# A change to a kernel

A Trainium2 kernel in raw Bass. Each change is traced through the code before it is run; then its result is given, and at the end why.

## The inputs

From the reference program:

~~~python
D_MODEL = 1024
BATCH = 1
SEQ = 256
DEPTH = 2
GRID_W = 64
CTX_LEN = 256
N_MIXERS = 2
Q_BLOCK = 128
NORM_EPS = 1e-6
ROPE_THETA = 10000.0
N_MOD = 6
MLA_HEADS = 8
MLA_Q_RANK = 384
MLA_KV_RANK = 256
MLA_NOPE_DIM = 128
MLA_ROPE_DIM = 64
MLA_V_DIM = 128
GQA_HEADS = 8
GQA_KV_HEADS = 2
GQA_GROUP = GQA_HEADS // GQA_KV_HEADS
GQA_HEAD_DIM = 128
PEER_HEADS = 8
PEER_N_KEYS = 128
PEER_N_EXPERTS = PEER_N_KEYS * PEER_N_KEYS
PEER_KEY_DIM = 256
PEER_HALF_DIM = PEER_KEY_DIM // 2
PEER_TOPK = 16
PEER_CHUNK = 128
kernel_name = 'hybrid_mla_gqa_peer_dit'
_drawn_inputs = setup_inputs
def setup_inputs(seed: int = 0) -> dict:
    key = jax.random.key(seed)
    ks = jax.random.split(key, 64)
    counter = [0]
    def nrm(shape, scale):
        k = ks[counter[0]]
        counter[0] += 1
        return jax.random.normal(k, shape, jnp.float32) * scale
    def gain(n):
        return 1.0 + nrm((n,), 0.02)
    d = D_MODEL
    inp = {
        'x': nrm((BATCH, SEQ, d), 1.0),
        'c': nrm((BATCH, d), 1.0),
        'ctx': nrm((BATCH, CTX_LEN, d), 1.0),
        'c_ctx': nrm((d,), 1.0),
    }
    for i in range(DEPTH):
        pre = 'l%d_' % i
        inp[pre + 'ada_w'] = nrm((d, N_MOD * d), 0.5 * d ** -0.5)
        inp[pre + 'ada_b'] = nrm((N_MOD * d,), 0.01)
        inp[pre + 'norm_mix'] = gain(d)
        inp[pre + 'norm_ffn'] = gain(d)
        if i % N_MIXERS == 0:
            inp[pre + 'mla_w_in'] = nrm((d, MLA_Q_RANK + MLA_KV_RANK + MLA_ROPE_DIM), d ** -0.5)
            inp[pre + 'mla_q_norm'] = gain(MLA_Q_RANK)
            inp[pre + 'mla_w_uq'] = nrm((MLA_Q_RANK, MLA_HEADS * (MLA_NOPE_DIM + MLA_ROPE_DIM)), MLA_Q_RANK ** -0.5)
            inp[pre + 'mla_kv_norm'] = gain(MLA_KV_RANK)
            inp[pre + 'mla_w_ukv'] = nrm((MLA_KV_RANK, MLA_HEADS * (MLA_NOPE_DIM + MLA_V_DIM)), MLA_KV_RANK ** -0.5)
            inp[pre + 'mla_w_o'] = nrm((MLA_HEADS * MLA_V_DIM, d), (MLA_HEADS * MLA_V_DIM) ** -0.5)
        else:
            inp[pre + 'gqa_w_qkv'] = nrm((d, (GQA_HEADS + 2 * GQA_KV_HEADS) * GQA_HEAD_DIM), d ** -0.5)
            inp[pre + 'gqa_q_norm'] = gain(GQA_HEAD_DIM)
            inp[pre + 'gqa_k_norm'] = gain(GQA_HEAD_DIM)
            inp[pre + 'gqa_w_o'] = nrm((GQA_HEADS * GQA_HEAD_DIM, d), (GQA_HEADS * GQA_HEAD_DIM) ** -0.5)
        inp[pre + 'peer_w_query'] = nrm((d, PEER_HEADS * PEER_KEY_DIM), d ** -0.5)
        inp[pre + 'peer_k1'] = nrm((PEER_HEADS, PEER_N_KEYS, PEER_HALF_DIM), PEER_HALF_DIM ** -0.5)
        inp[pre + 'peer_k2'] = nrm((PEER_HEADS, PEER_N_KEYS, PEER_HALF_DIM), PEER_HALF_DIM ** -0.5)
        inp[pre + 'peer_u'] = nrm((PEER_N_EXPERTS, d), d ** -0.5)
        inp[pre + 'peer_v'] = nrm((PEER_N_EXPERTS, d), 1.0)
    inp['norm_out'] = gain(d)
    return inp
def setup_inputs(seed=0):
    import zlib
    import numpy as np
    out = dict(_drawn_inputs(seed))
    spreads = {}
    factors = {'l0_norm_mix': 4.983,
     'l0_mla_q_norm': 7.521,
     'l0_mla_kv_norm': 4.278,
     'l1_ada_b': 2.704,
     'l1_norm_mix': 8.0,
     'l1_gqa_q_norm': 8.0,
     'l1_gqa_k_norm': 8.0,
     'norm_out': 7.697,
     'l1_norm_ffn': 6.757}
    for name, (base, spread) in spreads.items():
        noise = np.random.default_rng([zlib.crc32(name.encode()), seed]).standard_normal(out[name].shape)
        drawn = base * np.exp(spread * noise) if base else spread * noise
        out[name] = __import__('jax').numpy.asarray(drawn.astype(out[name].dtype))
    for name, factor in factors.items():
        out[name] = (out[name] * factor).astype(out[name].dtype)
    return out
~~~

## The kernel

This version passes the check below. Parts that the changes do not touch are left out, as marked.

~~~python
import math
from contextlib import ExitStack
import numpy as np
import concourse.bass as bass
from concourse import mybir
F32, BF16, U32, I32 = mybir.dt.float32, mybir.dt.bfloat16, mybir.dt.uint32, mybir.dt.int32
ALU = mybir.AluOpType
ACT = mybir.ActivationFunctionType
AX = mybir.AxisListType
P = 128
D = 1024
KD = D // P
CTX, SEQ = 256, 256
TOK = CTX + SEQ
NC = TOK // P
CC = CTX // P
EPS = 1e-6
H = 8
NOPE, ROPE = 128, 64
QR, KVR = 384, 256
KQ, KKV = QR // P, KVR // P
HALF = 384
GKV = 2
NKEY = 128
TOPK = 16
MODW = 6 * D
LAYERS = 2
SH_A, SC_A, G_A, SH_F, SC_F, G_F = range(6)
LAT, CON = 0, 1
NEG = -3.0e38
# ... lines 31 to 38 stand in the diff
    def built(self, *args, **more):
        self.phase_sems = []
        build(self, *args, **more)
        self.nc.clear_and_free_semaphores(self.phase_sems)
        self.nc.all_engine_barrier()
    return built
class Kernel:
    def __init__(self, nc, dram, out):
        self.nc, self.dram, self.out = nc, dram, out
        self.names = 0
    def sem(self, name):
        self.names += 1
        handle = self.nc.alloc_semaphore(name=f"{name}_{self.names}")
        self.phase_sems.append(handle)
        return handle
    def lasting_sem(self, name):
        self.names += 1
        return self.ctx.enter_context(self.nc.semaphore(f"{name}_{self.names}"))
    def view(self, region, at, *shape, dtype=None):
        n = int(np.prod(shape))
        v = region[:, at:at + n]
        if dtype is not None:
            v = v.bitcast(dtype)
        if len(shape) == 2:
            v = v.rearrange("p (a b) -> p a b", a=shape[0])
        if len(shape) == 3:
            v = v.rearrange("p (a b c) -> p a b c", a=shape[0], b=shape[1])
        return v
    def build(self):
        nc = self.nc
        with ExitStack() as ctx:
# ... lines 70 to 72 left out
            self.x = sb("x", [P, NC, D])
            self.h = sb("h", [P, NC * D])
            self.hT = self.view(sb("hT", [P, KD * TOK]), 0, KD, TOK)
            self.arena = sb("arena", [P, RING * 2 * D])
            self.aux = sb("aux", [P, 7296])
            self.small = sb("small", [P, 384 + P])
            self.bank = [ctx.enter_context(nc.psum_tensor(f"bank{i}", [P, 512], F32)) for i in range(8)]
            self.loaded_x = self.lasting_sem("loaded_x")
            self.adaln()
# ... lines 82 to 155 stand in the diff
        bc = v(self.arena, 0, 4, D)
        hT = self.hT
        junk = v(self.aux, 0, D)
        ssq, var, std, rstd = (v(self.small, 64 + 4 * i, NC) for i in range(4))
        sem = self.sem
        bc_loaded, sq_done, mean_done, sqrt_done, rstd_done = (sem(n) for n in ("bc_loaded", "sq_done", "mean_done", "sqrt_done", "rstd_done"))
        scaled, h_ready, t_done, t_copied = sem("scaled"), sem("h_ready"), sem("t_done"), sem("t_copied")
        first, n = chunks[0], len(chunks)
        base = layer * MODW
# ... lines 165 to 170 stand in the diff
                        sp.dma_start(bc[:, 2 * kd + j, :], src.broadcast_to([P, D])).then_inc(bc_loaded, 16)
                if prefetch:
                    prefetch(sp)
            @block.scalar
            def _(act):
                act.wait_ge(self.loaded_x, 32)
                for i, c in enumerate(chunks):
                    if i:
                        act.wait_ge(sq_done, i)
                    nc.scalar.activation(junk, self.x[:, c, :], ACT.Square, accum_out=ssq[:, c:c + 1]).then_inc(sq_done, 1)
                act.wait_ge(mean_done, 1)
                nc.scalar.activation(std[:, first:], var[:, first:], ACT.Sqrt).then_inc(sqrt_done, 1)
                for i, c in enumerate(chunks):
                    for q in range(2):
                        act.wait_ge(t_done, 2 * i + q + 1)
                        nc.scalar.copy(hT[:, 4 * q:4 * q + 4, c * P:(c + 1) * P],
                                       self.bank[(2 * i + q) % 8][:].rearrange("p (a b) -> p a b", a=4)).then_inc(t_copied, 1)
            @block.vector
            def _(dve):
                dve.wait_ge(sq_done, n)
                nc.vector.tensor_scalar(var[:, first:], ssq[:, first:], 1.0 / D, EPS, ALU.mult, ALU.add).then_inc(mean_done, 1)
                dve.wait_ge(sqrt_done, 1)
                nc.vector.reciprocal(rstd[:, first:], std[:, first:]).then_inc(rstd_done, 1)
                dve.wait_ge(rstd_done, 1)
                dve.wait_ge(bc_loaded, 64)
                for i, c in enumerate(chunks):
                    hc = self.h[:, c * D:(c + 1) * D]
                    nc.vector.scalar_tensor_tensor(out=hc, in0=self.x[:, c, :], scalar=rstd[:, c:c + 1], in1=bc[:, 2 * kind(c), :],
                                                   op0=ALU.mult, op1=ALU.mult).then_inc(scaled, 1)
                    dve.wait_ge(scaled, i + 1)
                    nc.vector.tensor_tensor(hc, hc, bc[:, 2 * kind(c) + 1, :], ALU.add).then_inc(h_ready, 1)
            @block.tensor
            def _(pe):
                pe.wait_ge(self.loaded_x, 32)
                for i, c in enumerate(chunks):
                    pe.wait_ge(h_ready, i + 1)
                    for q in range(2):
                        for k in range(4):
                            kk = 4 * q + k
                            last = nc.tensor.transpose(self.bank[(2 * i + q) % 8][:, k * P:(k + 1) * P],
                                                       self.h[:, c * D + kk * P:c * D + (kk + 1) * P], self.ident[:])
                        last.then_inc(t_done, 1)
# ... lines 213 to 219 left out
        self.rope_cols = v(self.arena, 7168, TOK)
# ... lines 221 to 231 left out
    def mla_in(self):
        nc, v, sem = self.nc, self.view, self.sem
        hT, rr = self.hT, self.rope_rows
        cT = self.cT = v(self.arena, 8192, 6, TOK)
# ... lines 236 to 241 left out
        an_ready, kr_step, bank_free, t_done, t_copied = (sem(n) for n in ("an_ready", "kr_step", "bank_free", "t_done", "t_copied"))
        with nc.Block() as block:
            @block.tensor
            def _(pe):
                pe.wait_ge(self.w_in_loaded, 48)
                def project(c):
                    for half in range(2):
                        if c >= 2:
                            pe.wait_ge(bank_free, c - 1)
                        for k in range(KD):
                            last = nc.tensor.matmul(self.bank[2 * (c % 2) + half][:, 0:HALF], hT[:, k, c * P:(c + 1) * P],
                                                    self.w_in[:, k, half * HALF:(half + 1) * HALF], start=(k == 0), stop=(k == KD - 1))
                        last.then_inc(a_done, 1)
                def transposes(c):
# ... lines 256 to 258 left out
                    for j in range(6):
                        last = nc.tensor.transpose(self.bank[4 + j // 3][:, (j % 3) * P:(j % 3 + 1) * P], an[:, c % 2, j * P:(j + 1) * P], self.ident[:])
# ... lines 261 to 268 left out
            def _(act):
                for c in range(NC):
                    act.wait_ge(a_done, 2 * c + 2)
                    b = self.bank[2 * (c % 2)], self.bank[2 * (c % 2) + 1]
                    if c:
                        act.wait_ge(sq_done, 2 * c)
                    nc.scalar.activation(junk[:, 0:QR], b[0][:, 0:QR], ACT.Square, accum_out=ssq[:, c, 0:1]).then_inc(sq_done, 1)
                    nc.scalar.activation(junk[:, QR:QR + KVR], b[1][:, 0:KVR], ACT.Square, accum_out=ssq[:, c, 1:2]).then_inc(sq_done, 1)
                    act.wait_ge(mean_done, 2 * c + 2)
                    nc.scalar.activation(std[:, c, :], var[:, c, :], ACT.Sqrt).then_inc(sqrt_done, 1)
                    act.wait_ge(rstd_done, c + 1)
                    if c >= 2:
                        act.wait_ge(t_done, 2 * (c - 1))
                    nc.scalar.mul(an[:, c % 2, 0:QR], b[0][:, 0:QR], rstd[:, c, 0:1]).then_inc(an_ready_a, 1)
                    nc.scalar.mul(an[:, c % 2, QR:QR + KVR], b[1][:, 0:KVR], rstd[:, c, 1:2]).then_inc(an_ready_a, 1)
            @block.vector
            def _(dve):
                step = 0
                for c in range(NC):
                    b1 = self.bank[2 * (c % 2) + 1]
                    dve.wait_ge(sq_done, 2 * c + 2)
                    for j, width in enumerate((QR, KVR)):
                        nc.vector.tensor_scalar(var[:, c, j:j + 1], ssq[:, c, j:j + 1], 1.0 / width, EPS, ALU.mult, ALU.add).then_inc(mean_done, 1)
# ... lines 292 to 295 left out
                    dst = an[:, c % 2, QR + KVR:QR + KVR + ROPE]
                    nc.vector.tensor_tensor(kr[:, 0, 0:ROPE], b1[:, KVR:KVR + ROPE], rr[:, c, 0:ROPE], ALU.mult).then_inc(kr_step, 1)
                    nc.vector.tensor_tensor(kr[:, 1, 0:ROPE], b1[:, KVR + ROPE:KVR + 2 * ROPE], rr[:, c, ROPE:2 * ROPE], ALU.mult).then_inc(kr_step, 1)
                    dve.wait_ge(kr_step, step + 2)
                    nc.vector.tensor_tensor(dst, kr[:, 0, 0:ROPE], kr[:, 1, 0:ROPE], ALU.add).then_inc(kr_step, 1)
                    dve.wait_ge(kr_step, step + 3)
                    nc.vector.tensor_copy(an[:, c % 2, QR + KVR + ROPE:2 * HALF], dst).then_inc(kr_step, 1)
# ... lines 303 to 305 left out
                    dve.wait_ge(an_ready_a, 2 * c + 2)
                    dve.wait_ge(kr_step, step)
                    dve.sem_inc(an_ready, 1)
                    dve.sem_inc(bank_free, 1)
                    for j in range(6):
                        dve.wait_ge(t_done, 2 * c + j // 3 + 1)
                        src, dst = self.bank[4 + j // 3][:, (j % 3) * P:(j % 3 + 1) * P], cT[:, j, c * P:(c + 1) * P]
                        if j < 5:
# ... lines 314 to 320 stand in the diff
        OT = self.hT
# ... lines 322 to 328 stand in the diff
        S_BANK, T_BANK, O_BANK = (3, 4), (5, 6), 7
        lo, hi = chunks[0] * P, (chunks[-1] + 1) * P
        with nc.Block() as block:
            @block.sync
            def _(sp):
# ... lines 334 to 351 stand in the diff
                    for i, (q, k) in enumerate(terms):
                        last = nc.tensor.matmul(self.bank[S_BANK[u % 2]][:, 0:keys_of(c)], q, k, start=(i == 0), stop=(i == len(terms) - 1))
                    last.then_inc(s_done, 1)
                def transposes(u):
                    c = units[u][1]
                    pe.wait_ge(p_ready, u + 1)
                    if u >= 2:
                        pe.wait_ge(pt_copied, u - 1)
                    for t in range(keys_of(c) // P):
                        last = nc.tensor.transpose(self.bank[T_BANK[u % 2]][:, t * P:(t + 1) * P], probs[:, u % 2, t * P:(t + 1) * P], self.ident[:])
                    last.then_inc(pt_done, 1)
                def values(u):
                    hd, c = units[u]
                    pe.wait_ge(pt_copied, u + 1)
                    if u % nch == 0 and hd:
                        pe.wait_ge(o_copied, hd)
                    n = keys_of(c) // P
                    for t in range(n):
                        last = nc.tensor.matmul(self.bank[O_BANK][:, c * P:(c + 1) * P], v_rows(hd, t), pT[:, u % 2, t * P:(t + 1) * P],
                                                start=(t == 0), stop=(t == n - 1))
                    last.then_inc(pv_done, 1)
                if head_proj:
                    proj(0)
                for u in range(U + 2):
                    if u < U:
                        scores(u)
                        if head_proj and u % nch == 1 and units[u][0] + 1 < H:
                            proj(units[u][0] + 1)
                    if 1 <= u <= U:
# ... lines 381 to 386 stand in the diff
                    pre("act", act)
                def exps(u):
                    c = units[u][1]
                    act.wait_ge(mx_done, u + 1)
                    if u >= 2:
                        act.wait_ge(pt_done, u - 1)
                    nc.scalar.activation(probs[:, u % 2, 0:keys_of(c)], self.bank[S_BANK[u % 2]][:, 0:keys_of(c)], ACT.Exp,
                                         bias=nbias[:, u:u + 1], scale=scale, accum_out=rsum[:, u:u + 1]).then_inc(exp_done, 1)
                def copy_pt(u):
                    c = units[u][1]
                    act.wait_ge(pt_done, u + 1)
                    if u >= 2:
# ... lines 399 to 410 stand in the diff
            def _(dve):
                if pre:
                    pre("dve", dve)
                def maxima(u):
                    c = units[u][1]
                    dve.wait_ge(s_done, u + 1)
                    nc.vector.tensor_reduce(nmax[:, u:u + 1], self.bank[S_BANK[u % 2]][:, 0:keys_of(c)], AX.X, ALU.max, negate=True).then_inc(mx, 1)
                    dve.wait_ge(mx, u + 1)
                    nc.vector.tensor_scalar(nbias[:, u:u + 1], nmax[:, u:u + 1], scale, None, ALU.mult).then_inc(mx_done, 1)
                def normalise(u):
                    c = units[u][1]
                    dve.wait_ge(exp_done, u + 1)
                    nc.vector.reciprocal(rinv[:, u:u + 1], rsum[:, u:u + 1]).then_inc(rinv_done, 1)
                    dve.wait_ge(rinv_done, u + 1)
                    pr = probs[:, u % 2, 0:keys_of(c)]
                    nc.vector.tensor_scalar(pr, pr, rinv[:, u:u + 1], None, ALU.mult).then_inc(p_ready, 1)
                def copy_out(hd):
# ... lines 428 to 443 stand in the diff
    def mla_attention(self):
        nc, v = self.nc, self.view
        cT = self.cT
# ... lines 447 to 452 stand in the diff
            if who == "pe":
                eng.wait_ge(self.w_up_loaded, 64)
                for c in range(NC):
                    for n in range(2):
                        for k in range(KKV):
                            last = nc.tensor.matmul(self.bank[2 * c + n][:], cT[:, KQ + k, c * P:(c + 1) * P], self.w_uv[:, k, n * 512:(n + 1) * 512],
                                                    start=(k == 0), stop=(k == KKV - 1))
                        last.then_inc(v_done, 1)
                eng.wait_ge(v_copied, 8)
            if who == "act":
                for i in range(0, 8, 2):
                    eng.wait_ge(v_done, i + 1)
                    nc.scalar.copy(V[:, i // 2, 0:512], self.bank[i][:]).then_inc(v_copied, 1)
            if who == "dve":
# ... lines 467 to 497 stand in the diff
        self.keys = v(self.aux, 3072, NKEY)
        self.diag = v(self.aux, 3712, 2 * GRP, P)
        self.first = [(self.wq, self.keys), (v(self.aux, 3712, KD, P), v(self.small, 384, NKEY))]
        if layer == 1:
            for side in range(2):
                self.first.append((v(self.h, side * KD * P, KD, P), self.x[:, 0, side * NKEY:(side + 1) * NKEY]))
        self.first_loaded = self.lasting_sem("first_loaded")
        for j, (wq, keys) in enumerate(self.first):
            sp.dma_start(wq, self.w_query_rows(layer, j)).then_inc(self.first_loaded, 16)
            sp.dma_start(keys, self.key_rows(layer, j)).then_inc(self.first_loaded, 16)
    @phase
    def peer(self, layer, chunks):
        nc, v, sem = self.nc, self.view, self.sem
# ... lines 511 to 515 left out
        scores = v(self.aux, 0, 2, NC, 2 * NKEY)
# ... lines 517 to 536 left out
        before = 2 * GRP * 2 * D
# ... lines 538 to 555 left out
        Q_BANK, S_BANK = self.bank[4], self.bank[5]
# ... lines 557 to 559 left out
        def job_of(i, it):
            hd, c = place[i]
# ... lines 562 to 572 left out
        with nc.Block() as block:
            @block.sync
            def _(sp):
# ... lines 576 to 579 left out
                for kd in kinds:
                    seg = layer * MODW + G_F * D
# ... lines 582 to 595 left out
            def _(pool):
                nc.gpsimd.iota(iota_i, pattern=[[1, TOPK]], base=0, channel_multiplier=0).then_inc(iota_done, 1)
                with pool.Fori(0, H // 2) as it:
                    for i in range(body):
                        pool.wait_ge(idx_ready, it * body + i + 1)
                        pool.sem_inc(token, 1)
                        for g in range(NG):
                            pool.wait_ge(slots_free, it * (body * NG) + i * NG + g + 1)
                            pool.sem_inc(token, 1)
                            for k in range(g * GRP, (g + 1) * GRP):
                                nc.gpsimd.indirect_dma_start(
                                    out=ring[:, k, :], out_offset=None, in_=table,
                                    in_offset=bass.IndirectOffsetOnAxis(ap=idx[:, i % 2, k:k + 1], axis=0)).then_inc(gathered[k], 16)
# ... lines 609 to 870 left out
    def gqa_in(self):
        nc, v, sem = self.nc, self.view, self.sem
        NQK = H + GKV
        V = self.gV = v(self.arena, 0, NC, GKV * P)
# ... lines 875 to 881 left out
        a_done, sq_done, chain, mean_done, sqrt_done, bank_free, r_ready, t_done, t_copied, v_copied = (
# ... lines 883 to 885 left out
        def src(c, j):
# ... lines 887 to 890 left out
        with nc.Block() as block:
            @block.tensor
            def _(pe):
                pe.wait_ge(self.w_qkv_loaded, 48)
                def project(c):
                    if c >= 2:
                        pe.wait_ge(bank_free, c - 1)
                    for n in ((0, 1, 2) if c >= CC else (2,)):
                        for k in range(KD):
                            last = nc.tensor.matmul(self.bank[3 * (c % 2) + n][:], self.hT[:, k, c * P:(c + 1) * P], self.w_qkv[:, k, n * 512:(n + 1) * 512],
                                                    start=(k == 0), stop=(k == KD - 1))
                    last.then_inc(a_done, 1)
                def transposes(c):
                    pe.wait_ge(r_ready, c + 1)
                    groups = ([list(range(0, 4)), list(range(4, 8))] if c >= CC else []) + [[8, 9]]
                    for i, g in enumerate(groups):
# ... lines 907 to 909 left out
                        for jj, j in enumerate(g):
                            last = nc.tensor.transpose(self.bank[6 + n % 2][:, jj * P:(jj + 1) * P], n3[:, j, :], self.ident[:])
# ... lines 912 to 918 left out
            def _(act):
                for c in range(NC):
                    act.wait_ge(a_done, c + 1)
                    if c:
                        act.wait_ge(sq_done, sq_before[c])
                    for j in heads(c):
                        nc.scalar.activation(junk[:, j, :], src(c, j), ACT.Square, accum_out=ssq[:, c, j:j + 1]).then_inc(sq_done, 1)
                    nc.scalar.copy(V[:, c, :], self.bank[3 * (c % 2) + 2][:, GKV * P:2 * GKV * P]).then_inc(v_copied, 1)
                    act.wait_ge(mean_done, c + 1)
                    j0 = heads(c)[0]
                    nc.scalar.activation(std[:, c, j0:], var[:, c, j0:], ACT.Sqrt).then_inc(sqrt_done, 1)
            @block.vector
            def _(dve):
# ... lines 932 to 936 left out
                for c in range(NC):
# ... lines 938 to 940 left out
                    nc.vector.tensor_scalar(var[:, c, j0:], ssq[:, c, j0:], 1.0 / P, EPS, ALU.mult, ALU.add).then_inc(mean_done, 1)
# ... lines 942 to 949 left out
                    dve.sem_inc(bank_free, 1)
# ... lines 951 to 962 left out
                    link(nc.vector.tensor_tensor(n3[:, hs, :], n3[:, hs, :], n2[:, hs, :], ALU.add))
                    dve.sem_inc(r_ready, 1)
                    cols = slice(c * P, (c + 1) * P)
                    groups = ([(qT, 0, 4), (qT, 4, 4)] if c >= CC else []) + [(kT, 0, 2)]
                    for i, (dst, at, m) in enumerate(groups):
                        n = t_before[c] + i
                        dve.wait_ge(t_done, n + 1)
                        nc.vector.tensor_copy(dst[:, at:at + m, cols], self.bank[6 + n % 2][:, 0:m * P].rearrange("p (a b) -> p a b", b=P)).then_inc(t_copied, 1)
# ... lines 971 to 977 stand in the diff
        every = list(range(NC))
        if i == 0:
            self.norm(0, SH_A, SC_A, every, self.mla_weights)
            self.mla_in()
            self.mla_attention()
            ffn = every
        else:
            self.norm(1, SH_A, SC_A, every, self.gqa_weights)
# ... lines 986 to 990 left out
    def finish(self):
        nc, v, sem = self.nc, self.view, self.sem
# ... lines 993 to 995 left out
        g_loaded, sq_done, mean_done, sqrt_done, rstd_done, o_ready, stored = (
            sem(n) for n in ("g_loaded", "sq_done", "mean_done", "sqrt_done", "rstd_done", "o_ready", "stored"))
        with nc.Block() as block:
            @block.sync
            def _(sp):
                sp.dma_start(gain, self.dram["norm_out"].broadcast_to([P, D])).then_inc(g_loaded, 16)
                for i in range(2):
                    sp.wait_ge(o_ready, i + 1)
                    sp.dma_start(self.out[0, i * P:(i + 1) * P, :], self.h[:, i * D:(i + 1) * D]).then_inc(stored, 16)
                sp.wait_ge(stored, 32)
            @block.scalar
            def _(act):
                for i in range(2):
                    if i:
                        act.wait_ge(sq_done, i)
                    nc.scalar.activation(junk, self.x[:, CC + i, :], ACT.Square, accum_out=ssq[:, i:i + 1]).then_inc(sq_done, 1)
                act.wait_ge(mean_done, 1)
                nc.scalar.activation(std, var, ACT.Sqrt).then_inc(sqrt_done, 1)
            @block.vector
            def _(dve):
                dve.wait_ge(sq_done, 2)
                nc.vector.tensor_scalar(var, ssq, 1.0 / D, EPS, ALU.mult, ALU.add).then_inc(mean_done, 1)
                dve.wait_ge(sqrt_done, 1)
                nc.vector.reciprocal(rstd, std).then_inc(rstd_done, 1)
                dve.wait_ge(rstd_done, 1)
                dve.wait_ge(g_loaded, 16)
                for i in range(2):
                    nc.vector.scalar_tensor_tensor(out=self.h[:, i * D:(i + 1) * D], in0=self.x[:, CC + i, :], scalar=rstd[:, i:i + 1], in1=gain,
                                                   op0=ALU.mult, op1=ALU.mult).then_inc(o_ready, 1)
def rope_tables(rot):
    rows = SEQ // 64
# ... lines 1027 to 1035 left out
def kernel(**inputs):
# ... lines 1037 to 1039 left out
    def tiles(w):
# ... lines 1041 to 1044 left out
    def ahead(w):
        return np.concatenate([w, w[0:4]])
    cos, sin = rope_tables(ROPE)
    gcos, gsin = rope_tables(P)
    w_in = g["l0_mla_w_in"]
    uq = g["l0_mla_w_uq"].reshape(QR, H, NOPE + ROPE)
    uqr = uq[:, :, NOPE:]
    ukv = g["l0_mla_w_ukv"].reshape(KVR, H, 256)
    arrays = {
# ... lines 1054 to 1062 stand in the diff
        "gcol": np.concatenate([g["l0_mla_q_norm"].reshape(KQ, P), g["l0_mla_kv_norm"].reshape(KKV, P)]).T,
        "w_uq": tiles(np.concatenate([uq, swap(uqr, ROPE // 4)], axis=2).reshape(QR, H * 256)),
        "w_uk": tiles(ukv[:, :, :P].reshape(KVR, H * P)),
        "w_uv": tiles(ukv[:, :, P:].reshape(KVR, H * P)),
        "w_o0": tiles(g["l0_mla_w_o"]),
        "w_o1": tiles(g["l1_gqa_w_o"]),
        "w_qkv": tiles(g["l1_gqa_w_qkv"]),
        "rope_g": np.concatenate([gcos, gsin], axis=1).reshape(NC, P, 2 * P).transpose(1, 0, 2),
        "gain_g": np.concatenate([g["l1_gqa_q_norm"], g["l1_gqa_k_norm"]])[None],
# ... lines 1072 to 1079 left out
    dram = {k: nc.dram_tensor(f"in_{k}", a.shape, mybir.dt.from_np(a.dtype), kind="ExternalInput").ap() for k, a in arrays.items()}
# ... lines 1081 to 1085 left out
~~~

## The check

Each version is built for the chip and then run in the instruction-level simulator with its race detector on. The run must end, and the outputs must be finite and agree with the reference within bounds. A version can fail by a data race, a semaphore race, a deadlock, NaN or inf, wrong values, a read of memory that it has not written, or a refusal by the build. The simulator fills memory that was never written with NaN and refuses most reads of bytes that still belong to an earlier tile.

## Change 1, to the kernel above

~~~diff
--- before.py
+++ after.py
@@ -31,8 +31,10 @@
 GRP = 4
 NG = TOPK // GRP
 RING = TOPK
-ADA_SLOTS = 4
-ADA_CHUNK = 512
+Q = 32
+NQ = P // Q
+ADA = NQ * 512
+ADA_ROUNDS = MODW // ADA
 def kind(c):
     return CON if c < CC else LAT
 def phase(build):
@@ -82,74 +84,90 @@
             self.layer(0)
             self.layer(1)
             self.finish()
+    def ada_places(self, layer, rows_at, gains_at):
+        self.rows = self.view(rows_at[0], rows_at[1], ADA_ROUNDS, 512)
+        self.gains = gains_at[0][:, gains_at[1]:gains_at[1] + 512]
+        self.ada_rows_loaded = self.sem("ada_rows_loaded")
+        self.ada_sum, self.ada_added, self.ada_done = self.sem("ada_sum"), self.sem("ada_added"), self.sem("ada_done")
+        self.mod_stored[layer] = self.lasting_sem("mod_stored")
+    def ada_load_rows(self, layer, eng):
+        bias = self.dram["ada_b"][layer:layer + 1, :].rearrange("o (i s n) -> s o i n", s=NQ, n=512)
+        for s in range(NQ):
+            eng.dma_start(self.rows[s * Q:(s + 1) * Q], bias[s].broadcast_to([Q, ADA_ROUNDS, 512])).then_inc(self.ada_rows_loaded, 16)
+            eng.dma_start(self.gains[s * Q:(s + 1) * Q], self.dram["gains"][layer, s:s + 1, :].broadcast_to([Q, 512])).then_inc(self.ada_rows_loaded, 16)
+    def ada_store(self, layer, eng):
+        eng.wait_ge(self.ada_done, 5)
+        dst = self.modd[:, layer * MODW:(layer + 1) * MODW].rearrange("k (i s n) -> s k i n", s=NQ, n=512)
+        for s in range(NQ):
+            eng.dma_start(dst[s], self.rows[s * Q:s * Q + 2]).then_inc(self.mod_stored[layer], 16)
+    def ada_products(self, bank, k, weights):
+        for s in range(NQ):
+            last = self.nc.tensor.matmul(bank[s * Q:(s + 1) * Q, :], self.cs[:, k, :], weights[:, s * 512:(s + 1) * 512],
+                                         start=(k == 0), stop=(k == KD - 1))
+        return last
+    def ada_add(self, bank, i):
+        r = self.rows[:, i, :]
+        return self.nc.vector.tensor_tensor(r, r, bank[:], ALU.add)
+    def ada_scales(self, dve):
+        for i, seg in ((0, SC_A), (2, SC_F)):
+            first = seg * D // 512 - i * NQ
+            r = self.rows[first * Q:(first + 2) * Q, i, :]
+            self.nc.vector.scalar_tensor_tensor(out=r, in0=r, scalar=1.0, in1=self.gains[first * Q:(first + 2) * Q, :],
+                                                op0=ALU.add, op1=ALU.mult).then_inc(self.ada_done, 1)
+        dve.sem_inc(self.ada_done, 3)
+    def ada_weights(self, layer, i, k):
+        return self.dram["ada"][layer, bass.ds(i * KD + k, 1), :, :].rearrange("a p n -> p (a n)")
     @phase
     def adaln(self):
         nc, d, v = self.nc, self.dram, self.view
-        slots = v(self.arena, 0, ADA_SLOTS, KD * ADA_CHUNK)
-        rows = self.arena[0:2, 16384:16384 + LAYERS * MODW]
-        bias = self.aux[0:2, 0:MODW]
-        gains = self.h[0:2, 0:2 * LAYERS * D]
-        cols, cs = v(self.small, 0, KD, 2), v(self.small, 16, KD, 2)
+        slots = v(self.arena, 0, KD, ADA)
+        self.cs = v(self.aux, 7040, KD, Q)
+        cols = v(self.small, 0, KD, 2)
         sem = self.sem
-        loaded_c, loaded_bias, silu_done = sem("loaded_c"), sem("loaded_bias"), sem("silu_done")
-        w_loaded = [sem(f"w_loaded{s}") for s in range(ADA_SLOTS)]
-        w_free, mm_done, bank_free, dve, stored = sem("w_free"), sem("mm_done"), sem("bank_free"), sem("dve_step"), sem("stored")
-        bias_used, bias1_loaded = sem("bias_used"), sem("bias1_loaded")
-        per_layer = MODW // ADA_CHUNK
-        rounds = per_layer // ADA_SLOTS
+        loaded_c, silu_done, cs_zero = sem("loaded_c"), sem("silu_done"), sem("cs_zero")
+        w_loaded = [sem(f"w_loaded{k}") for k in range(KD)]
+        w_free, bank_free = sem("w_free"), sem("bank_free")
         self.modd = nc.dram_tensor("mod_rows", (2, LAYERS * MODW), F32, kind="Internal").ap()
+        self.mod_stored = [None] * LAYERS
+        self.ada_places(0, (self.aux, 0), (self.aux, 1536))
+        bank = self.bank[0]
         with nc.Block() as block:
             @block.sync
             def _(sp):
-                sp.dma_start(cols, d["c_cols"]).then_inc(loaded_c, 16)
-                with sp.Fori(0, LAYERS * rounds) as it:
-                    for s in range(ADA_SLOTS):
-                        sp.wait_ge(w_free, it * ADA_SLOTS + s + 1)
-                        sp.dma_start(slots[:, s, :], d["ada"][bass.ds(it * ADA_SLOTS + s, 1), :, :].rearrange("a p n -> p (a n)")).then_inc(w_loaded[s], 16)
-                sp.wait_ge(dve, 4)
-                sp.dma_start(self.modd, rows).then_inc(stored, 16)
-                sp.wait_ge(stored, 16)
+                with sp.Fori(0, ADA_ROUNDS) as it:
+                    for k in range(KD):
+                        sp.wait_ge(w_free, it * KD + k + 1)
+                        sp.dma_start(slots[:, k, :], self.ada_weights(0, it, k)).then_inc(w_loaded[k], 16)
+                self.ada_store(0, sp)
+                sp.wait_ge(self.mod_stored[0], 16 * NQ)
             @block.scalar
             def _(act):
-                act.dma_start(bias, d["ada_b"][0]).then_inc(loaded_bias, 16)
-                act.dma_start(gains, d["gains"]).then_inc(loaded_bias, 16)
+                act.dma_start(cols, d["c_cols"]).then_inc(loaded_c, 16)
+                self.ada_load_rows(0, act)
                 act.dma_start(self.ident[:], d["ident"]).then_inc(self.loaded_x, 16)
                 act.dma_start(self.x[:], d["tokens"]).then_inc(self.loaded_x, 16)
                 act.wait_ge(loaded_c, 16)
-                nc.scalar.activation(cs, cols, ACT.Silu).then_inc(silu_done, 1)
-                act.wait_ge(bias_used, per_layer)
-                act.dma_start(bias, d["ada_b"][1]).then_inc(bias1_loaded, 16)
+                act.wait_ge(cs_zero, 1)
+                nc.scalar.activation(self.cs[:, :, 0:2], cols, ACT.Silu).then_inc(silu_done, 1)
             @block.tensor
             def _(pe):
+                pe.sem_inc(w_free, KD)
                 pe.wait_ge(silu_done, 1)
-                pe.sem_inc(w_free, ADA_SLOTS)
-                with pe.Fori(0, LAYERS * rounds) as it:
-                    for s in range(ADA_SLOTS):
-                        pe.wait_ge(w_loaded[s], it * 16 + 16)
-                        pe.wait_ge(bank_free, it * ADA_SLOTS + s + 1)
-                        for k in range(KD):
-                            last = nc.tensor.matmul(self.bank[s][0:2, :], cs[:, k, :], slots[:, s, k * ADA_CHUNK:(k + 1) * ADA_CHUNK],
-                                                    start=(k == 0), stop=(k == KD - 1))
-                        last.then_inc(mm_done, 1)
+                with pe.Fori(0, ADA_ROUNDS) as it:
+                    pe.wait_ge(bank_free, it + 1)
+                    for k in range(KD):
+                        pe.wait_ge(w_loaded[k], it * 16 + 16)
+                        self.ada_products(bank, k, slots[:, k, :]).then_inc(w_free, 1)
             @block.vector
-            def _(dve_e):
-                dve_e.sem_inc(bank_free, ADA_SLOTS)
-                for layer in range(LAYERS):
-                    dve_e.wait_ge(loaded_bias if layer == 0 else bias1_loaded, 32 if layer == 0 else 16)
-                    with dve_e.Fori(0, rounds) as it:
-                        for s in range(ADA_SLOTS):
-                            dve_e.wait_ge(mm_done, it * ADA_SLOTS + layer * per_layer + s + 1)
-                            nc.vector.tensor_tensor(rows[:, bass.ds(it * (ADA_SLOTS * ADA_CHUNK) + layer * MODW + s * ADA_CHUNK, ADA_CHUNK)],
-                                                    self.bank[s][0:2, :],
-                                                    bias[:, bass.ds(it * (ADA_SLOTS * ADA_CHUNK) + s * ADA_CHUNK, ADA_CHUNK)],
-                                                    ALU.add).then_inc(bank_free, 1)
-                            dve_e.sem_inc(w_free, 1)
-                    dve_e.wait_ge(bank_free, ADA_SLOTS + (layer + 1) * per_layer)
-                    dve_e.sem_inc(bias_used, per_layer)
-                    for n, seg in enumerate((SC_A, SC_F)):
-                        r = rows[:, layer * MODW + seg * D:layer * MODW + (seg + 1) * D]
-                        g = gains[:, (2 * layer + n) * D:(2 * layer + n + 1) * D]
-                        nc.vector.scalar_tensor_tensor(out=r, in0=r, scalar=1.0, in1=g, op0=ALU.add, op1=ALU.mult).then_inc(dve, 1)
+            def _(dve):
+                nc.vector.memset(self.cs, 0.0).then_inc(cs_zero, 1)
+                dve.sem_inc(bank_free, 1)
+                dve.wait_ge(self.ada_rows_loaded, 32 * NQ)
+                for i in range(ADA_ROUNDS):
+                    dve.wait_ge(w_free, (i + 2) * KD)
+                    self.ada_add(bank, i).then_inc(bank_free, 1)
+                dve.wait_ge(bank_free, 1 + ADA_ROUNDS)
+                self.ada_scales(dve)
     @phase
     def norm(self, layer, seg_sh, seg_sc, chunks, prefetch=None):
         nc, v = self.nc, self.view
@@ -165,6 +183,7 @@
         with nc.Block() as block:
             @block.sync
             def _(sp):
+                sp.wait_ge(self.mod_stored[layer], 16 * NQ)
                 for kd in (LAT, CON):
                     for j, seg in enumerate((seg_sc, seg_sh)):
                         src = self.modd[kd:kd + 1, base + seg * D:base + (seg + 1) * D]
@@ -314,7 +333,7 @@
                             nc.vector.tensor_scalar(dst, src, self.gcol[:, j:j + 1], None, ALU.mult).then_inc(t_copied, 1)
                         else:
                             nc.vector.tensor_copy(dst, src).then_inc(t_copied, 1)
-    def attention(self, layer, chunks, keys_of, v_rows, v_tiles_of, score_terms, scale, head_proj=None, pre=None):
+    def attention(self, layer, chunks, keys_of, v_rows, score_terms, scale, head_proj=None, pre=None, between=None):
         nc, v, sem = self.nc, self.view, self.sem
         probs = v(self.aux, 0, 2, TOK)
         pT = v(self.aux, 1024, 2, TOK)
@@ -322,7 +341,7 @@
         nmax, nbias, rsum, rinv = (v(self.small, 128 + 32 * i, 32) for i in range(4))
         s_done, mx, mx_done, exp_done, rinv_done, p_ready, pt_done, pt_copied, pv_done, o_done, o_copied = (
             sem(n) for n in ("s_done", "mx", "mx_done", "exp_done", "rinv_done", "p_ready", "pt_done", "pt_copied", "pv_done", "o_done", "o_copied"))
-        proj_done, proj_copied = sem("proj_done"), sem("proj_copied")
+        proj_done = sem("proj_done")
         nch = len(chunks)
         units = [(hd, c) for hd in range(H) for c in chunks]
         U = len(units)
@@ -334,18 +353,18 @@
                 if pre:
                     pre("sp", sp)
                 self.first_queries(layer, sp)
+                if between:
+                    between("sp", sp, 0)
             @block.tensor
             def _(pe):
                 if pre:
                     pre("pe", pe)
                 def proj(hd):
-                    if hd:
-                        pe.wait_ge(proj_copied, 3 * hd)
                     head_proj("pe", pe, hd, proj_done)
                 def scores(u):
                     hd, c = units[u]
                     if head_proj:
-                        pe.wait_ge(proj_copied, 3 * hd + 3)
+                        head_proj("scores", pe, hd)
                     if u >= 2:
                         pe.wait_ge(exp_done, u - 1)
                     terms = score_terms(hd, c)
@@ -381,6 +400,8 @@
                         transposes(u - 1)
                     if u >= 2:
                         values(u - 2)
+                    if between:
+                        between("pe", pe, u)
             @block.scalar
             def _(act):
                 if pre:
@@ -399,12 +420,12 @@
                         act.wait_ge(pv_done, u - 1)
                     nc.scalar.copy(pT[:, u % 2, 0:keys_of(c)], self.bank[T_BANK[u % 2]][:, 0:keys_of(c)]).then_inc(pt_copied, 1)
                 if head_proj:
-                    head_proj("act", act, 0, proj_copied, proj_done, s_done)
+                    head_proj("act", act, 0, proj_done, s_done)
                 for u in range(U + 1):
                     if u < U:
                         exps(u)
                         if head_proj and u % nch == 1 and units[u][0] + 1 < H:
-                            head_proj("act", act, units[u][0] + 1, proj_copied, proj_done, s_done)
+                            head_proj("act", act, units[u][0] + 1, proj_done, s_done)
                     if u >= 1:
                         copy_pt(u - 1)
             @block.vector
@@ -428,16 +449,18 @@
                     dve.wait_ge(pv_done, nch * (hd + 1))
                     nc.vector.tensor_copy(OT[:, hd, lo:hi], self.bank[O_BANK][:, lo:hi]).then_inc(o_copied, 1)
                 if head_proj:
-                    head_proj("dve", dve, 0, proj_copied, proj_done, s_done)
+                    head_proj("dve", dve, 0, proj_done, s_done)
                 for u in range(U + 1):
                     if u < U:
                         maxima(u)
                         if head_proj and u % nch == 1 and units[u][0] + 1 < H:
-                            head_proj("dve", dve, units[u][0] + 1, proj_copied, proj_done, s_done)
+                            head_proj("dve", dve, units[u][0] + 1, proj_done, s_done)
                     if u >= 1:
                         normalise(u - 1)
                     if u > nch and (u - 1) % nch == 0:
                         copy_out((u - 1) // nch - 1)
+                    if between:
+                        between("dve", dve, u)
                 if nch > 1:
                     copy_out(H - 1)
     @phase
@@ -447,6 +470,13 @@
         V = v(self.arena, 0, NC, D)
         qn, qr, kn = (v(self.arena, 4096 + 1024 * i, 2, TOK) for i in range(3))
         v_done, v_copied = self.sem("v_done"), self.sem("v_copied")
+        qk_copied, rot_copied = self.sem("qk_copied"), self.sem("rot_copied")
+        ada_slots = [v(self.h, 0, ADA), v(self.h, ADA, ADA), v(self.arena, 21504, ADA)]
+        w_loaded = [self.sem(f"ada_loaded{i}") for i in range(len(ada_slots))]
+        w_used, bank_read = self.sem("ada_used"), self.sem("ada_bank_read")
+        self.ada_places(1, (self.aux, 4736), (self.arena, 21504 + ADA))
+        ada_bank = self.bank[2]
+        steps = ADA_ROUNDS * KD
         def pre(who, eng):
             if who == "sp":
                 eng.dma_start(self.w_o, self.dram["w_o0"]).then_inc(self.w_o_loaded, 16)
@@ -467,31 +497,65 @@
                 for i in range(1, 8, 2):
                     eng.wait_ge(v_done, i + 1)
                     nc.vector.tensor_copy(V[:, i // 2, 512:1024], self.bank[i][:]).then_inc(v_copied, 1)
+        def between(who, eng, u):
+            if who == "sp":
+                self.ada_load_rows(1, eng)
+                for n in range(steps):
+                    if n >= len(ada_slots):
+                        eng.wait_ge(w_used, n - len(ada_slots) + 1)
+                    eng.dma_start(ada_slots[n % len(ada_slots)], self.ada_weights(1, n // KD, n % KD)).then_inc(w_loaded[n % len(ada_slots)], 16)
+                self.ada_store(1, eng)
+            if who == "pe" and 3 <= u < 3 + steps:
+                n = u - 3
+                eng.wait_ge(w_loaded[n % len(ada_slots)], 16 * (n // len(ada_slots) + 1))
+                if n and n % KD == 0:
+                    eng.wait_ge(bank_read, n // KD)
+                self.ada_products(ada_bank, n % KD, ada_slots[n % len(ada_slots)]).then_inc(w_used, 1)
+            if who == "dve" and u >= 4 and (u - 3) % KD == 1 and u - 4 <= steps:
+                i = (u - 4) // KD - 1
+                if i >= 0:
+                    if i == 0:
+                        eng.wait_ge(self.ada_rows_loaded, 32 * NQ)
+                    eng.wait_ge(w_used, (i + 1) * KD)
+                    self.ada_add(ada_bank, i).then_inc(bank_read, 1)
+                if i == ADA_ROUNDS - 1:
+                    eng.wait_ge(bank_read, ADA_ROUNDS)
+                    self.ada_scales(eng)
         def head_proj(who, eng, hd, *sems):
+            if who == "scores":
+                eng.wait_ge(qk_copied, 2 * hd + 2)
+                eng.wait_ge(rot_copied, hd + 1)
+                return
             if who == "pe":
                 done, = sems
                 for j in range(3):
+                    if j == 0 and hd:
+                        eng.wait_ge(qk_copied, 2 * hd)
+                    if j == 1 and hd:
+                        eng.wait_ge(rot_copied, hd)
+                    if j == 2:
+                        eng.wait_ge(qk_copied, 2 * hd + 1)
                     src, w, tiles = [(0, self.w_uq[:, :, hd * 256:hd * 256 + 128], KQ), (0, self.w_uq[:, :, hd * 256 + 128:hd * 256 + 256], KQ),
                                      (KQ, self.w_uk[:, :, hd * P:(hd + 1) * P], KKV)][j]
                     for k in range(tiles):
-                        last = nc.tensor.matmul(self.bank[j][:], w[:, k, :], cT[:, src + k, :], start=(k == 0), stop=(k == tiles - 1))
+                        last = nc.tensor.matmul(self.bank[j % 2][:], w[:, k, :], cT[:, src + k, :], start=(k == 0), stop=(k == tiles - 1))
                     last.then_inc(done, 1)
                 return
-            copied, done, s_done = sems
+            done, s_done = sems
             if hd >= 2:
                 eng.wait_ge(s_done, NC * (hd - 1))
             if who == "act":
                 for j, dst in ((0, qn), (2, kn)):
                     eng.wait_ge(done, 3 * hd + j + 1)
-                    nc.scalar.copy(dst[:, hd % 2, :], self.bank[j][:]).then_inc(copied, 1)
+                    nc.scalar.copy(dst[:, hd % 2, :], self.bank[j % 2][:]).then_inc(qk_copied, 1)
             else:
                 eng.wait_ge(done, 3 * hd + 2)
-                nc.vector.tensor_tensor(qr[:, hd % 2, :], self.bank[1][:], self.rope_cols, ALU.mult).then_inc(copied, 1)
+                nc.vector.tensor_tensor(qr[:, hd % 2, :], self.bank[1][:], self.rope_cols, ALU.mult).then_inc(rot_copied, 1)
         self.attention(
-            0, list(range(NC)), lambda c: CTX if c < CC else TOK, lambda hd, t: V[:, t, hd * P:(hd + 1) * P], None,
+            0, list(range(NC)), lambda c: CTX if c < CC else TOK, lambda hd, t: V[:, t, hd * P:(hd + 1) * P],
             lambda hd, c: [(qn[:, hd % 2, c * P:(c + 1) * P], kn[:, hd % 2, 0:CTX if c < CC else TOK]),
                            (qr[:, hd % 2, c * P:(c + 1) * P], cT[:, 5, 0:CTX if c < CC else TOK])],
-            1.0 / math.sqrt(NOPE + ROPE), head_proj, pre)
+            1.0 / math.sqrt(NOPE + ROPE), head_proj, pre, between)
     def first_queries(self, layer, sp):
         v = self.view
         self.wq = v(self.aux, 2048, KD, P)
@@ -971,7 +1035,7 @@
     @phase
     def gqa_attention(self):
         self.attention(
-            1, list(range(CC, NC)), lambda c: TOK, lambda hd, t: self.gV[:, t, (hd // 4) * P:(hd // 4 + 1) * P], None,
+            1, list(range(CC, NC)), lambda c: TOK, lambda hd, t: self.gV[:, t, (hd // 4) * P:(hd // 4 + 1) * P],
             lambda hd, c: [(self.gqT[:, hd, c * P:(c + 1) * P], self.gkT[:, hd // 4, :])],
             1.0 / math.sqrt(P))
     def layer(self, i):
@@ -1054,9 +1118,9 @@
         "c_cols": np.stack([g["c"][0], g["c_ctx"]]).reshape(2, KD, P).transpose(2, 1, 0),
         "tokens": np.concatenate([g["ctx"][0], g["x"][0]]).reshape(NC, P, D).transpose(1, 0, 2),
         "ident": np.eye(P, dtype=np.float32),
-        "ada": np.concatenate([g[f"l{i}_ada_w"].reshape(KD, P, MODW // ADA_CHUNK, ADA_CHUNK).transpose(2, 1, 0, 3).reshape(-1, P, KD * ADA_CHUNK) for i in range(LAYERS)]),
-        "ada_b": np.stack([np.stack([g[f"l{i}_ada_b"]] * 2) for i in range(LAYERS)]),
-        "gains": np.stack([np.concatenate([g[f"l{i}_{n}"] for i in range(LAYERS) for n in ("norm_mix", "norm_ffn")])] * 2),
+        "ada": np.stack([g[f"l{i}_ada_w"].reshape(KD, P, ADA_ROUNDS, ADA).transpose(2, 0, 1, 3).reshape(-1, P, ADA) for i in range(LAYERS)]),
+        "ada_b": np.stack([g[f"l{i}_ada_b"] for i in range(LAYERS)]),
+        "gains": np.stack([np.concatenate([g[f"l{i}_norm_ffn"], g[f"l{i}_norm_mix"]]).reshape(NQ, 512) for i in range(LAYERS)]),
         "w_in": tiles(np.concatenate([w_in, swap(w_in[:, QR + KVR:], ROPE // 4)], axis=1)),
         "rope_rows": np.concatenate([cos, sin], axis=1).reshape(NC, P, 2 * ROPE).transpose(1, 0, 2),
         "rope_cols": np.concatenate([cos, sin], axis=1).T,
~~~

### Trace

1. The diff, hunk by hunk.
- Constants: Q=32, NQ=4, ADA=2048, ADA_ROUNDS=6144/2048=3.
- `ada_*` helpers: `rows` [P,3,512], `gains` [P,512]; semaphores `ada_rows_loaded`, `ada_done`, `mod_stored[layer]`; four 32-partition matmuls per k.
- `adaln`: slots at arena 0..16384, rows at aux 0..1536, gains at aux 1536..2048, `cs` at aux 7040..7296, bank 0; layer 0 only.
- `norm`: SP waits for `mod_stored[layer]` >= 64.
- `attention`: `v_tiles_of` and `proj_copied` go; `between` is called for SP once and for PE and DVE after each u.
- `mla_attention`: three ada slots (h 0, h 2048, arena 21504), rows at aux 4736, gains at arena 23552, bank 2; projections use banks 0 and 1 with `qk_copied` and `rot_copied`.
- `gqa_attention`: one argument dropped. Host arrays `ada`, `ada_b` and `gains` reshaped.

2. Index layout. Column i*2048 + s*512 + n goes to quadrant s, round i. SC_A is columns 1024..2047, so i=0 and s=2,3: `first = 1024//512 - 0 = 2`. SC_F is 4096..5119, so i=2 and s=0,1: `first = 8 - 8 = 0`. `gains` holds norm_ffn in s=0,1 and norm_mix in s=2,3, which matches both slices. The host `ada` is (2,24,128,2048), indexed by i*KD+k, in agreement with `transpose(2, 0, 1, 3)`. The values line up.

3. Operands. `cs[:, k, :]` is a 32-column stationary operand and the output is `bank[s * Q:(s + 1) * Q, :]`, starting at 0, 32, 64 or 96. Does `start=(k == 0)` for s=1 clear the bits of s=0 in the same bank? The Trainium skill's PSUM page says the clear covers the bank only in the 32-partition quadrants written, so the four groups are independent. Each output row is 512 fp32, one bank. `scalar_tensor_tensor` takes both SBUF inputs from the same start partition (64/64 or 0/0), and the add has one PSUM input. All are legal.

4. `cs` initialisation. Only columns 0:2 come from Silu. The other 30 come from `memset(self.cs, 0.0).then_inc(cs_zero, 1)`; ACT waits `cs_zero` before Silu, and PE waits `silu_done`. `cs` ends at 7296, exactly the size of aux. No unwritten read exists there.

5. `adaln` slots. PE starts `w_free` at 8. SP loads (0,k) at k+1, and (1,k) needs 9+k, which is the (k+1)-th product's increment. DVE add i waits (i+2)*8: 16, 24, 32, the last product of each round. PE round it waits `bank_free` it+1: 1 from `sem_inc`, 2 after add 0, 3 after add 1. DVE waits 4 before the scales. The rounds run through.

6. `ada_done`. Two scale instructions add 1 each and `dve.sem_inc(self.ada_done, 3)` can fire before either completes. Does the store start early? It waits for 5 = 1+1+3, and with either scale missing the count is at most 4. That wait closes it.

7. Row loads. Eight DMAs give 128 = `32 * NQ`. Four stores give 64 = `16 * NQ`, and `adaln` waits for it on SP. `bias[s]` is [1,3,512] broadcast to [32,3,512], matching its destination.

8. Projections in two banks. For head hd, PE overwrites bank 0 for j=0 after `qk_copied` 2*hd, bank 1 after `rot_copied` hd, and bank 0 for j=2 after 2*hd+1. ACT adds two per head in order; DVE adds one. Scores wait 2*hd+2 and hd+1. Can PE's new mid-projection wait stick? At u=1, `proj(1)` waits `qk_copied` 3, which needs ACT past `exps(1)`. That needs `maxima(1)`, whose `scores(1)` PE issued beforehand. It proceeds.

9. `between` on PE. With nch=4 and H=8, U=32; PE runs u=0..33 and DVE u=0..32. `steps` = 3*8 = 24 and n=u-3. At u=3, n=0 waits only for its load. At u=10, n=7 completes round 0 and `w_used` reaches 8. At u=11, n=8: `if n and n % KD == 0: eng.wait_ge(bank_read, n // KD)` waits for `bank_read` >= 1.

10. Who raises `bank_read`? Only `self.ada_add(ada_bank, i).then_inc(bank_read, 1)` on DVE, under `(u - 3) % KD == 1`. The DVE trips are u=4 (i=-1, nothing), u=12 (i=0), u=20 (i=1) and u=28 (i=2). Thus the first increment is issued at DVE trip u=12.

11. Can DVE reach that call while PE stands at its u=11 wait? In trip 12, DVE first runs `maxima(12)`, starting with `dve.wait_ge(s_done, u + 1)`, that is `s_done` >= 13. Each `scores(u)` raises `s_done` by one, so 13 needs `scores(12)`. PE issues `scores(12)` at the top of its trip 12. Its `between("pe", pe, 11)` stands at the end of trip 11, before that. PE waits `bank_read` 1 with `s_done` at 12; DVE waits `s_done` 13 with `bank_read` at 0.

12. Could another path break the cycle? `last.then_inc(s_done, 1)` occurs only in `scores`, and `bank_read` has no initial increment. ACT in trip 12 waits `mx_done` 13, which also needs DVE's `maxima(12)`. SP in `between` only loads, then waits `ada_done`. PE executes its stream in order, so the `scores(12)` wait and matmuls cannot pass the blocked wait. Nothing frees either side, on any schedule. An add placed at DVE trip 11 would have matched the PE wait; the printed condition puts it one trip later.

13. SP loads in the same phase. Load n=3 waits `w_used` 1, n=4 waits 2, and so on. Each slot's semaphore has one DMA in flight, because `w_used` n-2 follows PE's wait on the earlier load. The first nine or so loads proceed before the stop.

14. The layer 1 store is waited for only by `norm(1)`, while its source aux 4736..6272 might be reused in layer 0's later phases. Those uses are in left-out lines, as is the placement of `w_uq`, `w_o` and `rope_rows` against arena 21504..24064. `first_queries` ends at aux 3712+1024 = 4736, just below the rows. The store question lies after the stop anyway.

15. Weighing. `adaln` and the following norm trace cleanly, and no earlier certain fault appears in the printed lines. The wait cycle between PE trip 11 and DVE trip 12 of `mla_attention` is certain on every schedule. Hidden placements could only add a possible race before it. The forecast is a deadlock.

Verdict before the run: it deadlocks (chance of passing: 3 in 100).

### Result

The version deadlocked.

~~~text
DeadlockException: Deadlock detected!
simulate(): machine quiescent with 25 timeline(s) still parked — deadlock:
  Core 0: PE waits for DVE, DVE waits for PE.
  The program has branches, so an instruction said to be still to come may never run.
  Core 0: PE is stuck at I-984 (Matmult, kernel.py:105): ada_bank_read_51 (Sem109) is 0 and must be >= 1. DVE I-1771 (TensorTensor, kernel.py:110) would add 1, but comes 5 instructions after I-1762, where DVE is stuck; 2 more instructions would add to it.
  Core 0: DVE is stuck at I-1762 (TensorReduce, ke
~~~

## Trying a fix

Step 11 found this. PE's Matmult waiting for `ada_bank_read_51` >= 1 is product n=8 at trip 11; DVE's stuck TensorReduce I-1762 is `maxima(12)`, ahead of add I-1771. The repair must put each add in the trip where PE waits. The message is cut inside the DVE line.

~~~diff
--- before.py
+++ after.py
@@ -512,6 +512,6 @@
                     eng.wait_ge(bank_read, n // KD)
                 self.ada_products(ada_bank, n % KD, ada_slots[n % len(ada_slots)]).then_inc(w_used, 1)
-            if who == "dve" and u >= 4 and (u - 3) % KD == 1 and u - 4 <= steps:
-                i = (u - 4) // KD - 1
+            if who == "dve" and u >= 3 and (u - 3) % KD == 0 and u - 3 <= steps:
+                i = (u - 3) // KD - 1
                 if i >= 0:
                     if i == 0:
~~~

The adds move to DVE trips 11, 19 and 27. Each needs only products that PE issued one trip earlier, and DVE's other waits in those trips are met before PE's `between`. All three rounds and the scales remain within u=32. The main risk is hidden: layer 1's stores from aux 4736 are first awaited in `norm(1)`, so `peer` may overwrite their source if its left-out lines use that space. Chance of passing: 77 in 100.

The patched version failed with a data race.

~~~text
RaceCondition: Single-core race (core 0)
WRITE(aux) without proper synchronization with prior op READ(aux) that updates mod_stored_56 to 16, but this WRITE only waited on mod_stored_56 >= 0 since its last clear or decrement (5 increments before that are not counted). Both are SDMA packets (numbered per (queue, engine) ring, over the whole run, in the order their producers registered them): prior is packets on HWDGE queue of SP (qSPDynamicHW) engines 0,1 (#76 on engine 0); current is packets on HWDGE queue of SP (qSPDynamicHW) engines 0,1,2,3,4,5,6,7,8,9,10,11,12,13,14,15 (#87 on engine 0): the two DMAs spray these bytes over their en [cut]
[cut]
~~~

### A second try, on top of the first

The first fault is gone: the adds now run in PE's trips, and a second fault that the deadlock hid shows. `ada_bank_read_51` fixes the numbering: `ada_places(1, ...)` then takes 52 to 55 for its four phase semaphores and 56 for `mod_stored`. The READ of aux is therefore layer 1's first `ada_store` DMA, out of rows at aux 4736..6272. The WRITE is a later SP DMA into those bytes, likely a load of layer 0's `peer` in left-out lines. Its wait count is 0, as `norm(1)` alone waits on that semaphore; the phase barrier orders engines, and without a wait for the stores nothing here orders the two DMAs across rings. Moving the stores out of the wait-free phase end set it off. SP needs all 64 before the phase ends, as `adaln` does, which protects every later use of the rows.

~~~diff
--- before.py
+++ after.py
@@ -506,4 +506,5 @@
                     eng.dma_start(ada_slots[n % len(ada_slots)], self.ada_weights(1, n // KD, n % KD)).then_inc(w_loaded[n % len(ada_slots)], 16)
                 self.ada_store(1, eng)
+                eng.wait_ge(self.mod_stored[1], 16 * NQ)
             if who == "pe" and 3 <= u < 3 + steps:
                 n = u - 3
~~~

Four stores bring `mod_stored[1]` to exactly 64, so SP can leave `mla_attention` only when every read of the rows is over. The stores wait on `ada_done`, which DVE raises in trip 27 without needing SP again, so no new cycle arises. The later wait in `norm(1)` then holds at once. What remains is a conflict in left-out placements after this phase, which neither run has reached. Chance of passing: 87 in 100.

The patched version passed the check.

The passing run confirms that both faults are gone: the adds now precede the `maxima` calls that PE's waits held back, and SP waits for all 64 counts. It does not show which DMA overwrote the rows. That was a guess at left-out lines, and the patched version was not run on a chip.

Three sentences of the tries need correction. "The repair must put each add in the trip where PE waits" is too strict: add 0 only has to come after product n=7 and before `maxima(12)`, so the end of DVE trip 10 would serve too, and no PE wait belongs to the third add. "Each needs only products that PE issued one trip earlier" is false, since `w_used` 8 counts the products of trips 3 to 10. The "wait-free phase end" was not left by the stores but entered by them.

No work is undone; only the stores' overlap past the phase end is given up.

## Why change 1 failed

An increment must not lie behind a wait that its own engine can pass only after the increment's waiter has moved on. That follows from the code: each engine runs its stream in order. A chip would hang too, because the Trainium skill's TensorE page keeps matmuls in program order and the DVE queue strict FIFO. The chip case is not run.

A DMA's source may be rewritten only by a write that is ordered after the DMA's read. A wait for its completion count gives that order. So does a single ring, that is one queue of one DMA engine, where a later packet's write comes after an earlier packet's read. Here the read ran on engines 0 and 1 and the write on engines 0 to 15, and nothing orders packets across engines, so the wait was needed. Before the change `adaln` handled both layers in one phase, and SP ended it with `sp.wait_ge(stored, 16)`.

The trace in hindsight. The forecast of a deadlock was right, by the real cause. Steps 9 to 12 decided it, and step 12's remark that an add at DVE trip 11 would match the PE wait is borne out by the patched version.

Step 13 is false at "The first nine or so loads proceed before the stop". Load n waits for `w_used` n - 2 and `w_used` stops at 8, so loads 0 to 10, eleven, are free.

Step 14 left open the layer 1 store, which the printed lines wait for only in `norm(1)`. With the deadlock gone, the run of the first try failed there, so this was a second fault and not only a possible one. The run of the patched version reported no fault in the arena placements that the step could not see.

To carry over. When side work is interleaved into two engines' unrolled loops by trip number, write down the trip and the place within it of each wait and of its increment, and check that the incrementing engine needs nothing issued behind that wait to get there. When a store moves to another phase, move the wait that guards its source along with it.
